# A change to a kernel

A Trainium2 kernel in raw Bass. Each change is traced through the code before it is run; then its result is given, and at the end why.

## The inputs

From the reference program:

~~~python
D_MODEL = 2048
BATCH = 1
SEQ = 256
DEPTH = 2
GRID_W = 64
CTX_LEN = 256
HEAD_DIM = 128
BLOCK = 128
ROPE_THETA = 10000.0
EPS = 1e-6
NEG_INF = -1e30
A_HEADS = 8
A_KV_HEADS = 2
A_GROUP = A_HEADS // A_KV_HEADS
WINDOW = 128
A_WIDTH = A_HEADS * HEAD_DIM
A_KV = A_KV_HEADS * HEAD_DIM
B_WIDTH = 1024
HYENA_ORDER = 2
HYENA_BANDS = 16
HYENA_EMB = 1 + 2 * HYENA_BANDS
HYENA_HID = 64
SHORT_CONV = 3
DECAY_TARGET = 1e-2
DECAY_MAX = abs(math.log(DECAY_TARGET)) / 0.3
DECAY_MIN = abs(math.log(DECAY_TARGET)) / 1.5
C_HEADS = 8
C_KV_HEADS = 2
C_GROUP = C_HEADS // C_KV_HEADS
C_WIDTH = C_HEADS * HEAD_DIM
C_KV = C_KV_HEADS * HEAD_DIM
M_HEADS = 8
Q_LORA = 512
KV_LORA = 256
NOPE_DIM = 128
ROPE_DIM = 64
V_DIM = 128
QK_DIM = NOPE_DIM + ROPE_DIM
M_WIDTH = M_HEADS * V_DIM
BRANCH = A_WIDTH + B_WIDTH
EVEN_SPLIT = (A_WIDTH, A_KV, A_KV, 3 * B_WIDTH, BRANCH)
ODD_SPLIT = (C_WIDTH, C_KV, C_KV, Q_LORA, KV_LORA, ROPE_DIM, BRANCH)
EVEN_IN = sum(EVEN_SPLIT)
~~~

The reference program's inputs, by name, type and shape:

~~~text
x: float32 [1, 256, 2048]
c: float32 [1, 2048]
ctx: float32 [1, 256, 2048]
c_ctx: float32 [2048]
ada_w: float32 [2, 2048, 6144]
ada_b: float32 [2, 6144]
norm_g: float32 [2, 2048]
w_out: float32 [2, 2048, 2048]
ev_w_in: float32 [1, 2048, 6656]
ev_qn_g: float32 [1, 128]
ev_kn_g: float32 [1, 128]
ev_sink: float32 [1, 8]
ev_conv_w: float32 [1, 3, 3072]
ev_conv_b: float32 [1, 3072]
hy_w1: float32 [1, 33, 64]
hy_b1: float32 [1, 64]
hy_f1: float32 [1, 64]
hy_w2: float32 [1, 64, 64]
hy_b2: float32 [1, 64]
hy_f2: float32 [1, 64]
hy_w3: float32 [1, 64, 4096]
hy_bias: float32 [1, 2, 1024]
od_w_in: float32 [1, 2048, 4416]
od_qn_g: float32 [1, 128]
od_kn_g: float32 [1, 128]
od_cq_g: float32 [1, 512]
od_ckv_g: float32 [1, 256]
od_wuq: float32 [1, 512, 1536]
od_wukv: float32 [1, 256, 2048]
od_mq_g: float32 [1, 192]
od_mk_g: float32 [1, 192]
~~~

## The kernel

This version passes the check below. Parts that the changes do not touch are left out, as marked.

~~~python
from contextlib import ExitStack
import numpy as np
import concourse.bass as bass
from concourse import mybir
ACT = mybir.ActivationFunctionType
ALU = mybir.AluOpType
AX = mybir.AxisListType
F32 = mybir.dt.float32
F32R = mybir.dt.float32r
P = 128
D = 2048
SEQ = 256
CTX = 256
T = SEQ + CTX
KT = D // P
# ... lines 16 to 19 left out
BW = 1024
# ... lines 21 to 56 left out
def token_columns(a):
    h = np.concatenate([a["x"][0], a["ctx"][0]], axis=0)
    return {"hT": np.ascontiguousarray(h.T.reshape(KT, P, T).transpose(1, 0, 2))}
def modulation_tiles(a):
# ... lines 61 to 63 left out
    return {"ada_first": np.ascontiguousarray(first).reshape(ADA_PIECES, P, 2048), "ada_rest": rest}
# ... lines 65 to 67 left out
def shape_constants():
# ... lines 69 to 99 left out
    c["core"] = np.concatenate(
# ... lines 101 to 120 left out
    deltas = np.linspace(hi, lo, BW, dtype=f32)
    dec = np.exp(-tn[:, None] * deltas[None, :]).astype(f32)
    c["decay"] = np.ascontiguousarray(dec.reshape(2, P, BW).transpose(1, 0, 2).reshape(P, 2 * BW))
# ... lines 124 to 127 left out
def sbuf_map(nc):
# ... lines 129 to 131 left out
    for region, size in (("U", 65536), ("HL", 32768), ("RAW", 16384), ("EX", 8192), ("ADA", 24576), ("S", 47104), ("C", 13824),
# ... lines 133 to 136 left out
    def put(name, region, offset, shape, dt=F32):
        t = nc.alloc_sbuf_tensor_at(name, shape, dt, offset=at[region] + offset)
        return t
    K = 1024
    b.xh = put("xh", "U", 0, [P, 2, KT, 256], F32R)
    b.xl = put("xl", "U", 32 * K, [P, 2, KT, 256], F32R)
    b.wh = put("wh", "HL", 0, [P, 2, D], F32R)
    b.wl = put("wl", "HL", 16 * K, [P, 2, D], F32R)
    b.raw = put("raw", "RAW", 0, [P, 2, D])
    b.ada_acc = put("ada_acc", "ADA", 0, [P, 2, 2, 1024])
    b.ada_w = put("ada_w", "ADA", 16 * K, [P, 2, 1024])
    b.core = put("core", "C", 0, [P, 3456])
# ... lines 149 to 164 left out
    b.rows = put("rows", "U", 0, [P, 3, P])
    b.mlpw = put("mlpw", "U", 2 * K, [64, 384])
    b.zpos, b.w1, b.w2 = b.mlpw[0:33, 0:256], b.mlpw[0:33, 256:320], b.mlpw[:, 320:384]
    b.mlp0 = put("mlp0", "U", 4 * K, [64, 256])
    b.mlp1 = put("mlp1", "U", 5 * K, [64, 256])
    b.mlp3 = put("mlp3", "U", 6 * K, [64, 256])
    b.w3 = [put(f"w3_{o}", "U", (8 + 16 * o) * K, [P, BW]) for o in range(2)]
    b.xsq = [put(f"xsq{h}", "U", (16 + 32 * h) * K, [P, 4, T]) for h in range(2)]
    b.decay = put("decay", "U", 40 * K, [P, 2, BW])
    b.flt = put("flt", "U", 56 * K, [P, 4, 512])
    b.kstage = put("kstage", "HL", 0, [P, 2, 4, 512])
# ... lines 176 to 184 stand in the diff
    b.arow = put("arow", "S", 38 * K, [P, 2, 512])
    b.sqrow = put("sqrow", "S", 42 * K, [P, 512])
    b.tap = put("tap", "S", 44 * K, [1, 512])
    b.inv_sum = put("inv_sum", "V", 3968, [P, 2, 8])
    b.hT = put("hT", "S", 0, [P, KT, T])
# ... lines 190 to 194 left out
    b.nu = put("nu", "EX", 0, [P, 2, T])
# ... lines 196 to 237 left out
    b.silu0 = put("silu0", "U", 60 * K, [P, 2, 256])
    b.qo = put("qo", "ADA", 0, [P, 16, 256])
    b.ckvh = put("ckvh", "ADA", 16 * K, [P, 2, T], F32R)
    b.ckvl = put("ckvl", "ADA", 20 * K, [P, 2, T], F32R)
# ... lines 242 to 244 left out
    b.vgqa = put("vgqa", "U", 16 * K, [P, KV, 4, HD])
    b.cq = put("cq", "U", 20 * K, [P, 4, 256])
    b.cqh = put("cqh", "U", 24 * K, [P, 4, 256], F32R)
    b.cql = put("cql", "U", 28 * K, [P, 4, 256], F32R)
    at_col = 0
    views = {}
    for name, width in (("ident", P), ("ones", P), ("batch", 256), ("pick", 8 * P), ("swap128", P), ("swap64", P),
                    ("blocks64", P), ("ch", 256), ("sh", 256), ("cr", 256), ("sr", 256), ("mask", 512)):
        views[name] = b.core[:, at_col:at_col + width]
# ... lines 254 to 260 left out
COL = {"ada_b": 0, "norm_g": 96, "conv_w": 128, "conv_b": 200, "ev_qn": 224, "ev_kn": 225, "od_qn": 226,
       "od_kn": 227, "cq": 228, "ckv": 232, "mq_n": 234, "mk_n": 235, "mq_r": 236, "mk_r": 237, "c": 238,
# ... lines 263 to 268 stand in the diff
def ada_both(chunk):
    layer, n = ADA_CHUNKS[chunk]
    return layer == 0 or n < 4
def ada_piece(nc, dve, b, s, p):
# ... lines 273 to 281 left out
    else:
# ... lines 283 to 285 left out
        ins = nc.vector.scalar_tensor_tensor(out=acc[:, 0, :], in0=w, scalar=b.cond[:, k, 0:1], in1=acc[:, 0, :],
# ... lines 287 to 295 left out
    else:
        dve.wait_ge(s.ada_used, p)
        ins = nc.vector.scalar_tensor_tensor(out=acc[:, 1, :], in0=w, scalar=b.cond[:, k, 1:2], in1=acc[:, 1, :],
# ... lines 299 to 314 left out
        last = nc.vector.tensor_reduce(b.ada_part[:, v, :], acc[:, v, :].rearrange("p (n i) -> p n i", i=32), AX.X, ALU.add,
                                       apply_transpose=True)
# ... lines 317 to 324 left out
        last = nc.tensor.matmul(bank[32 * c:32 * c + 32, 0:8 * vecs].rearrange("p (v j) -> p v j", v=vecs),
                                b.quads[:], part[:, c], start=True, stop=True)
    last.then_inc(s.ada_summed, 1)
def ada_store(nc, dve, b, s, bank, chunk):
# ... lines 329 to 332 left out
    nc.vector.tensor_tensor(
        b.ada[:, layer, 0:vecs, 8 * n:8 * n + 8], bank[:, 0:8 * vecs].rearrange("p (v j) -> p v j", v=vecs),
# ... lines 335 to 344 stand in the diff
            return f, STAGE_TICK.index(tick - first)
    return None
def rows_kept(kind, n):
    order = []
    for tick in range(ADA_PIECES):
        if filter_stage(tick) is not None and filter_stage(tick)[1] == 1:
            order.append(("filter", filter_stage(tick)[0]))
        if tick == SQUARE_TICK + 2:
            order.append(("square", 0))
        if tick % 4 == 3:
            order.append(("ada", tick // 4))
    return order.index((kind, n)) + 1
# ... lines 357 to 380 stand in the diff
    def _(pool):
        for o in range(2):
            for side in range(2):
# ... lines 384 to 393 stand in the diff
                    s.k_out, 16)
# ... lines 395 to 413 stand in the diff
            pe.wait_ge(s.row_kept, rows_kept("ada", grp))
# ... lines 415 to 419 left out
        def square_sums(k):
            pe.wait_ge(s.x_squared, k + 1)
            strip = slice(32 * (k % 4), 32 * (k % 4) + 32)
            nc.tensor.matmul(ps[1][strip, :], b.ones[:, 0:32], b.xsq[k % 8 // 4][:, k % 4, :], start=(k < 4), stop=(k >= KT - 4),
                             skip_group_check=True).then_inc(s.x_summed, 1)
        def filters(f, stage):
            o, c = f // 2, f % 2
            if stage == 0:
                if f == 0:
                    pe.wait_ge(s.flt_in, 80)
                    pe.wait_ge(s.mlp_arg, 2)
                    pe.wait_ge(s.curved, 4)
                for n, i in enumerate((0, 2, 1, 3)):
                    if f > 0:
# ... lines 434 to 437 left out
            if stage == 1:
# ... lines 439 to 442 left out
                last.then_inc(s.flt_sum, 1)
            if stage == 2:
                pe.wait_ge(s.row_kept, rows_kept("filter", f))
                nc.tensor.matmul(ps[5][0:1, :], b.quads[:, 0:1], b.sabs[:], start=True, stop=True)
# ... lines 447 to 453 stand in the diff
                        last = nc.tensor.matmul(ps[2 + m // 2], b.lag[:, h, m * P:(m + 1) * P], b.flt_d[:, h, :],
                                                start=(h == 0), stop=(h == 1))
                    last.then_inc(s.k_mm, 1)
            if stage == 3:
                pe.wait_ge(s.flt_sd, 3 * f + 3)
                for m in (0, 2):
# ... lines 460 to 462 left out
                    last.then_inc(s.k_mm, 1)
        pe.wait_ge(s.cond_ready, 2)
        for tick in range(ADA_PIECES):
# ... lines 466 to 473 left out
            if tick in (SQUARE_TICK + 1, SQUARE_TICK + 2):
                for k in range(8 * (tick - SQUARE_TICK) - 8, 8 * (tick - SQUARE_TICK)):
                    square_sums(k)
            if tick == SQUARE_TICK + 3:
# ... lines 478 to 482 left out
            if tick == SQUARE_TICK + 4:
# ... lines 484 to 488 left out
            if tick in PAIR_TICK:
# ... lines 490 to 493 left out
                for k in PAIR_TICK[tick]:
# ... lines 495 to 501 left out
    @blk.scalar
    def _(act):
# ... lines 504 to 511 left out
        def keep_spectra(f, parts):
            for m in parts:
                act.wait_ge(s.k_mm, 4 * f + (m // 2 + 1 if m % 2 else 2 + m // 2 + 1))
                if f >= 2:
                    act.wait_ge(s.k_out, 32 * f)
                a.activation(b.kstage[:, f % 2, m, :], ps[2 + m // 2 if m % 2 else 4 + m // 2], ACT.Copy).then_inc(
                    s.k_scaled, 1)
        def shift(j):
            act.wait_ge(s.ada_stored, 3 * (j + 1))
            for k in range(4 * j, 4 * j + 4):
                act.wait_ge(s.norm_scaled, k + 1)
                if k >= 2:
                    act.wait_ge(s.norm_high, k - 1)
                    act.wait_ge(s.norm_low, k - 1)
                for v in range(2):
                    a.activation(b.nu[:, k % 2, 256 * v:256 * v + 256], b.hT[:, k, 256 * v:256 * v + 256], ACT.Identity,
                                 scale=b.gain[:, v, k:k + 1], bias=b.ada[:, 0, v, k:k + 1]).then_inc(s.norm_shifted, 1)
# ... lines 529 to 540 stand in the diff
                    act.wait_ge(s.flt_used, 4 * f + (1, 3, 2, 4)[i])
                    if f > 0:
                        act.wait_ge(s.flt_sum, 2 * f)
                    a.activation(b.flt_abs[:, i, :], b.flt[:, i, :], ACT.Abs).then_inc(s.flt_abs, 1)
            if filter_stage(tick) is not None:
                f, stage = filter_stage(tick)
                if stage == 1:
                    act.wait_ge(s.flt_sum, 2 * f + 1)
                    a.activation(b.sabs[:], ps[4], ACT.Copy).then_inc(s.row_kept, 1)
                if stage == 3:
                    keep_spectra(f, (1, 3))
            if tick == SQUARE_TICK + 2:
                act.wait_ge(s.x_summed, KT)
                a.activation(b.sqrow[:], ps[1], ACT.Copy).then_inc(s.row_kept, 1)
            if tick == SQUARE_TICK + 3:
# ... lines 556 to 573 stand in the diff
        v = nc.vector
        own = [0]
        def chain(ins):
            own[0] += 1
            ins.then_inc(s.dve0, 1)
# ... lines 579 to 585 stand in the diff
        dve.wait_ge(s.condt_in, 1)
        dve.wait_ge(s.curved, 1)
        chain(v.tensor_scalar(b.condt[:], b.condt[:], 0.5, 0.5, ALU.mult, ALU.add))
# ... lines 589 to 591 left out
        v.tensor_copy(b.condw[:, :, 0:2], b.cond[:]).then_inc(s.cond_ready, 1)
        def sine_argument(bank, bias, freq):
# ... lines 594 to 596 left out
            chain(v.tensor_scalar(b.mlp0[:], bank, b.cols[0:64, bias:bias + 1], b.cols[0:64, freq:freq + 1],
                                  ALU.add, ALU.mult))
            chain(v.tensor_scalar(b.mlp1[:], b.mlp0[:], 1.0 / (2 * np.pi), ROUND_MAGIC, ALU.mult, ALU.add))
            chain(v.tensor_scalar(b.mlp1[:], b.mlp1[:], -ROUND_MAGIC, None, ALU.add))
            for part in (c1, c2, c3):
                chain(v.scalar_tensor_tensor(out=b.mlp0[:], in0=b.mlp1[:], scalar=-part, in1=b.mlp0[:],
# ... lines 603 to 608 left out
        def filters(f, stage):
            o, c = f // 2, f % 2
            if stage == 0:
                for i in (0, 2, 1, 3):
                    dve.wait_ge(s.flt_mm, 4 * f + (1, 3, 2, 4)[i])
                    if f > 0:
                        dve.wait_ge(s.flt_abs, 4 * f)
                        dve.wait_ge(s.flt_sd, 3 * f)
                    else:
                        dve.wait_ge(s.flt_in, 80)
                    ins = v.tensor_tensor(b.flt[:, i, :], ps[2 + (0, 2, 1, 3)[i]], b.decay[:, i % 2, 512 * c:512 * c + 512],
                                          ALU.mult)
                    if i == 2:
                        chain(ins)
                        v.memset(b.flt[0:1, i, :], 0.0).then_inc(s.flt_used, 1)
# ... lines 624 to 626 left out
                if f > 0:
                    dve.wait_ge(s.k_mm, 4 * f)
                v.tensor_tensor(b.flt_d[:], b.flt[:, 0:2, :], b.flt[:, 2:4, :], ALU.subtract).then_inc(s.flt_sd, 1)
# ... lines 630 to 640 stand in the diff
            j, shifts = divmod(grp, 2)
            dve.wait_ge(s.ada_summed, grp + 1)
            at = 4 * j if shifts else KT + 4 * j
            turned = ps[6].rearrange("p (i q w) -> p w i q", i=4, q=4)[:, 0:2]
            chain(v.tensor_reduce(b.ada[:, 0, :, at:at + 4], turned, AX.X, ALU.add))
# ... lines 646 to 653 left out
        def split(j):
            for k in range(4 * j, 4 * j + 4):
                u = b.nu[:, k % 2, :].rearrange("p (v t) -> p v t", v=2)
                dve.wait_ge(s.norm_shifted, 2 * (k + 1))
                if k == 8:
                    dve.wait_ge(s.flt_mm, 16)
                    dve.wait_ge(s.flt_abs, 16)
                v.tensor_copy(b.xh[:, :, k, :], u).then_inc(s.norm_high, 1)
                dve.wait_ge(s.norm_high, k + 1)
                v.tensor_tensor(b.xl[:, :, k, :], u, b.xh[:, :, k, :].bitcast(F32), ALU.subtract).then_inc(s.norm_low, 1)
        for tick in range(ADA_PIECES):
# ... lines 665 to 668 left out
            if tick == SQUARE_TICK + 3:
                dve.wait_ge(s.norm_root, 1)
                v.reciprocal(b.nri[:, 0:4], b.nrs[:, 0:4]).then_inc(s.norm_rstd, 1)
# ... lines 672 to 684 stand in the diff
    pool.wait_ge(made, count)
    if n > 0:
        pool.wait_ge(s.squares_summed, n)
    x = b.hT[:, n, :]
# ... lines 689 to 694 left out
def norm_block(nc, blk, b, s, ps, g, t):
    @blk.sync
    def _(sp):
        load_raw(sp, b, s, t + 2, *l1_weights(g, 2))
# ... lines 699 to 704 stand in the diff
        for j in range(4):
            nc.tensor.matmul(ps[6][:, j:j + 1], b.nsum[:, j * P:(j + 1) * P], b.ones[:, 0:1], start=(j == 0), stop=False,
                             skip_group_check=True)
        pe.wait_ge(s.x_squared, KT + 1)
        for j in range(4):
            last = nc.tensor.matmul(ps[6][:, j:j + 1], b.hres[:, 0, j * P:(j + 1) * P], b.ones[:, 0:1], start=False,
                                    stop=True, skip_group_check=True)
        last.then_inc(s.norm_summed, 1)
        pe.wait_ge(s.norm_rstd, 3)
        for j in range(4):
            last = nc.tensor.matmul(ps[7][:, j * P:(j + 1) * P], b.nri[:, j:j + 1].to_broadcast([P, P]), b.ident,
                                    start=True, stop=True)
        last.then_inc(s.norm_spread, 1)
        pe.wait_ge(s.hi_done, t + 2)
        pe.wait_ge(s.lo_done, t + 2)
        for k in range(KT):
            for i in range(2 if k < KT - 4 else 1):
                last = pair_product(nc, pe, b, s, t, i, k, ps[i], KT + k + 1, KT + k + 1)
        last.then_inc(s.proj_done, 1)
        for k in range(KT - 4, KT):
            last = pair_product(nc, pe, b, s, t, 1, k, ps[1], KT + k + 1, KT + k + 1)
        last.then_inc(s.proj_done, 1)
    @blk.scalar
    def _(act):
        nc.scalar.activation(b.nrs[:, 4:5], b.small[:, 0:1], ACT.Sqrt)
        split_high(nc, act, b, s, t + 1)
        act.wait_ge(s.out_added, 2 * KT)
        nc.scalar.activation(b.hres[:, 0, :], b.hT[:, KT - 1, :], ACT.Square).then_inc(s.x_squared, 1)
        act.wait_ge(s.norm_summed, 2)
        nc.scalar.activation(b.nrs[:, 0:4], ps[6][:, 0:4], ACT.Sqrt, scale=1.0 / D, bias=b.small[:, 0:1]).then_inc(
            s.norm_root, 1)
        for k in range(KT):
            act.wait_ge(s.norm_scaled, KT + k + 1)
            if k >= 2:
                act.wait_ge(s.norm_high, KT + k - 1)
                act.wait_ge(s.norm_low, KT + k - 1)
            for v in range(2):
# ... lines 742 to 750 stand in the diff
        v = nc.vector
        gains = b.cols[:, COL["norm_g"] + KT:COL["norm_g"] + 2 * KT]
        v.scalar_tensor_tensor(out=b.gain[:], in0=b.ada[:, 1, :, KT:2 * KT], scalar=1.0,
                               in1=gains.unsqueeze(1).to_broadcast([P, 2, KT]), op0=ALU.add, op1=ALU.mult).then_inc(
                                   s.norm_rstd, 1)
        split_low(nc, dve, b, s, t + 1)
        dve.wait_ge(s.norm_root, 2)
        v.reciprocal(b.nri[:, 0:4], b.nrs[:, 0:4]).then_inc(s.norm_rstd, 1)
        dve.wait_ge(s.norm_spread, 2)
        for k in range(KT + 2):
            if k < KT:
                if k >= 4:
                    dve.wait_ge(s.norm_shifted, 2 * KT + 2 * (k - 3))
                v.tensor_tensor(b.ntmp[:, k % 4, :], b.hT[:, k, :], ps[7], ALU.mult).then_inc(s.norm_scaled, 1)
            if k >= 2:
                j = k - 2
                dve.wait_ge(s.norm_high, KT + j + 1)
                v.tensor_tensor(b.xl[:, :, j, :], b.nu[:, j % 2, :].rearrange("p (v t) -> p v t", v=2),
                                b.xh[:, :, j, :].bitcast(F32), ALU.subtract).then_inc(s.norm_low, 1)
        split_low(nc, dve, b, s, t + 2, KT * 64)
# ... lines 771 to 780 left out
def split_high(nc, act, b, s, t, width=D):
    act.wait_ge(s.raw_landed[t % 2], 16 * (t // 2 + 1))
    if t >= 2:
        act.wait_ge(s.proj_done, t - 1)
    if width == D // 2:
        nc.scalar.activation(halves(b.wh[:, t % 2, :]), twice(b.raw[:, t % 2, 0:width]), ACT.Copy).then_inc(s.hi_done, 1)
        return
    nc.scalar.activation(b.wh[:, t % 2, 0:width], b.raw[:, t % 2, 0:width], ACT.Copy).then_inc(s.hi_done, 1)
def split_low(nc, dve, b, s, t, width=D):
    dve.wait_ge(s.hi_done, t + 1)
    if width == D // 2:
        nc.vector.tensor_tensor(halves(b.wl[:, t % 2, :]), twice(b.raw[:, t % 2, 0:width]),
                                halves(b.wh[:, t % 2, :]).bitcast(F32), ALU.subtract).then_inc(s.lo_done, 1)
        return
    nc.vector.tensor_tensor(b.wl[:, t % 2, 0:width], b.raw[:, t % 2, 0:width],
                            b.wh[:, t % 2, 0:width].bitcast(F32), ALU.subtract).then_inc(s.lo_done, 1)
def pair_product(nc, pe, b, s, t, i, k, bank, high, low):
# ... lines 798 to 800 left out
    pe.wait_ge(s.norm_high, high)
    nc.tensor.matmul(out, wh[:, k, :], b.xh[:, :, k, :], start=(k == 0), stop=False)
    nc.tensor.matmul(out, wl[:, k, :], b.xh[:, :, k, :], start=False, stop=False)
    pe.wait_ge(s.norm_low, low)
    return nc.tensor.matmul(out, wh[:, k, :], b.xl[:, :, k, :], start=False, stop=(k == KT - 1))
def product(nc, pe, b, s, t, bank, first=0, count=2, ready=None):
# ... lines 807 to 811 left out
    if ready is not None:
        pe.wait_ge(s.lo_done, t + 1)
        for k in range(KT):
            pe.wait_ge(ready[0], k + 1)
            nc.tensor.matmul(out, wh[:, k, :], b.xh[:, seg, k, :], start=(k == 0), stop=False)
            nc.tensor.matmul(out, wl[:, k, :], b.xh[:, seg, k, :], start=False, stop=False)
# ... lines 818 to 821 left out
    for k in range(KT):
        nc.tensor.matmul(out, wh[:, k, :], b.xh[:, seg, k, :], start=(k == 0), stop=False)
        nc.tensor.matmul(out, wh[:, k, :], b.xl[:, seg, k, :], start=False, stop=False)
    pe.wait_ge(s.lo_done, t + 1)
    for k in range(KT):
        last = nc.tensor.matmul(out, wl[:, k, :], b.xh[:, seg, k, :], start=False, stop=(k == KT - 1))
# ... lines 828 to 859 left out
def layer0_block(nc, blk, b, s, banks, ps, g):
# ... lines 861 to 863 left out
    @blk.sync
    def _(sp):
        sp.wait_ge(s.ada_summed, ADA_GROUPS)
        sp.wait_ge(s.norm_shifted, 2 * KT)
        sp.dma_start(b.fwd[:], g.fwd.rearrange("p (a c) -> p a c", a=4)).then_inc(s.core_in, 16)
        sp.dma_start(b.inv[:], g.inv.rearrange("p (a c) -> p a c", a=4)).then_inc(s.core_in, 16)
        sp.dma_start(b.core[:, 4 * P:3456], g.core[:, 4 * P:3456]).then_inc(s.core_in, 16)
# ... lines 871 to 904 left out
    @blk.gpsimd
    def _(pool):
        pool.wait_ge(s.ada_pe_used, ADA_PIECES)
# ... lines 908 to 931 left out
    @blk.tensor
    def _(pe):
# ... lines 934 to 940 left out
            last.then_inc(s.zT, 1)
# ... lines 942 to 948 stand in the diff
            for q in range(4):
# ... lines 950 to 1076 left out
    @blk.scalar
    def _(act):
        a = nc.scalar
        def drain(i):
# ... lines 1081 to 1094 left out
            elif kind == "norm":
# ... lines 1096 to 1105 left out
                for half in range(2):
                    here, there = (slice(64 * h, 64 * h + 64) for h in (half, 1 - half))
                    a.activation(b.qsw[here, n % 2, :], bank[there, 0:256], ACT.Copy).then_inc(s.kept, 1)
                gain = COL["ev_qn"] if j else COL["ev_kn"]
                a.activation(b.qk[kv][:, j, :], bank, ACT.Copy, scale=b.cols[:, gain:gain + 1]).then_inc(s.kept, 1)
# ... lines 1111 to 1114 left out
                a.activation(b.sq[:, n % 2, :], bank, ACT.Square).then_inc(s.drained_act, 1)
            elif kind == "v":
                act.wait_ge(s.roped, 5 * ((i - A0) // 10) + 1)
                a.activation(b.vpre[:], bank, ACT.Copy).then_inc(s.drained_act, 1)
# ... lines 1119 to 1125 left out
        def ztok(z):
# ... lines 1127 to 1129 left out
            for c in range(2):
                a.activation(b.ztok[:, :, c * P:(c + 1) * P], ps[4 + c].rearrange("p (t c) -> p t c", t=4),
                             ACT.Copy).then_inc(s.ztok_ready, 1)
        def odd_halves(f):
            for c in range(2):
# ... lines 1135 to 1137 left out
                a.activation(b.odd[:, c], view2v(ps[(6, 2)[c]][:, 256:512]), ACT.Copy).then_inc(s.odd_kept_half, 1)
# ... lines 1139 to 1151 left out
        def copy_probT(u):
# ... lines 1153 to 1156 left out
            a.activation(b.probT[:, 0:2 * half, :], banks[:, 4:4 + half, :].rearrange("p b (k t) -> p (b k) t", k=2),
                         ACT.Copy).then_inc(s.probT_ready, 1)
        for i in range(L0_TILES):
            if i > 0:
                split_high(nc, act, b, s, t0 + i + 1)
# ... lines 1162 to 1167 left out
            if 0 <= kv < KV and r == 2:
                act.wait_ge(s.vT, kv + 1)
                a.activation(b.vtok[:, kv], ps[4].rearrange("p (t d) -> p t d", t=4), ACT.Copy).then_inc(
# ... lines 1171 to 1176 left out
            if 0 <= kv < KV and r == 6:
                act.wait_ge(s.ssq_mm, 6 * kv + 5)
                a.activation(b.sq[:, 0, :], ps[7], ACT.Copy).then_inc(s.rs_step, 1)
# ... lines 1180 to 1189 left out
    @blk.vector
    def _(dve):
# ... lines 1192 to 1263 left out
        def rope(kv, j):
            n = 5 * kv + j
            lat = b.qk[kv][:, j, 0:256]
# ... lines 1267 to 1273 stand in the diff
            v.tensor_tensor(lat, lat, b.ch, ALU.mult).then_inc(s.rope_cos, 1)
            dve.wait_ge(s.rope_sin, n + 1)
# ... lines 1276 to 1324 left out
        for i in range(L0_TILES):
            if i > 0:
                split_low(nc, dve, b, s, t0 + i + 1)
# ... lines 1328 to 1400 left out
def out_block(nc, blk, b, s, banks, ps, g, layer, t0):
# ... lines 1402 to 1404 left out
    @blk.sync
    def _(sp):
        def h_load(j):
            if j >= 2:
                sp.wait_ge(s.out_added, done(segs * (j - 1)))
            sp.dma_start(b.hres[:, j % 2, 0:width], (g.hT, g.hres_d)[layer][:, j, 0:width]).then_inc(
# ... lines 1411 to 1435 left out
    if layer == 0:
        @blk.gpsimd
        def _(pool):
            for i in range(OUT_TILES):
                for p in out_pieces(i):
                    ada_load(pool, b, s, g.ada_rest, p)
                if i > 0:
                    sum_squares(nc, pool, b, s, i - 1, s.out_added, 2 * i)
    @blk.tensor
    def _(pe):
        def to_tokens(j):
            grp = j // 4
            pe.wait_ge(s.out_added, done(j + 1))
            if j % 4 == 0 and grp >= 2:
                pe.wait_ge(s.out_copied, 2 * (grp - 1))
            for r in range(2):
                last = nc.tensor.transpose(ps[2 + 2 * (grp % 2) + r][:, P * (j % 4):P * (j % 4) + P],
                                           b.hT[:, j, P * r:P * r + P], b.ident)
            last.then_inc(s.out_turned, 1)
        for i in range(OUT_TILES):
            if layer == 0 and i in (7, 15):
                ada_columns(nc, pe, b, s, ps[7], 6 + i // 8)
            if i >= 2:
                pe.wait_ge(s.out_added, done(segs * (i - 1)))
            elif layer:
                pe.wait_ge(s.odd_drained, len(FILLS))
            product(nc, pe, b, s, t0 + i, ps[i % 2], first=layer, count=segs,
                    ready=((s.out_o_high, s.odd_o_high)[layer], (s.out_o_low, s.odd_o_low)[layer]) if i == 0 else None)
            if layer == 1 and i >= 1:
                to_tokens(i - 1)
        if layer == 1:
            to_tokens(OUT_TILES - 1)
    @blk.scalar
    def _(act):
        def copy_out(grp):
            act.wait_ge(s.out_turned, 4 * (grp + 1))
            if grp >= 2:
                act.wait_ge(s.out_tok_out[grp % 2], 16)
            for r in range(2):
                nc.scalar.activation(b.otok[:, grp % 2, r, :], ps[2 + 2 * (grp % 2) + r], ACT.Copy).then_inc(
                    s.out_copied, 1)
        if layer == 0:
            for k in range(KT):
                act.wait_ge(s.out_o_in[k % ORING], 16 * (k // ORING + 1))
                nc.scalar.activation(b.xh[:, :, k, :], b.orow[:, k % ORING, :].rearrange("p (v t) -> p v t", v=2),
                                     ACT.Copy).then_inc(s.out_o_high, 1)
        for i in range(OUT_TILES):
            if i + 1 < OUT_TILES or layer == 0:
                split_high(nc, act, b, s, t0 + i + 1)
            if layer == 1 and i >= 4 and i % 4 == 0:
                copy_out(i // 4 - 1)
        if layer == 1:
            copy_out(3)
    @blk.vector
    def _(dve):
        if layer == 0:
            for k in range(KT):
                dve.wait_ge(s.out_o_high, k + 1)
                nc.vector.tensor_tensor(b.xl[:, :, k, :], b.orow[:, k % ORING, :].rearrange("p (v t) -> p v t", v=2),
                                        b.xh[:, :, k, :].bitcast(F32), ALU.subtract).then_inc(s.out_o_low, 1)
        for i in range(OUT_TILES):
            if i + 1 < OUT_TILES or layer == 0:
                split_low(nc, dve, b, s, t0 + i + 1)
            if layer == 0 and i in (7, 15):
                ada_store(nc, dve, b, s, ps[7], 6 + i // 8)
            dve.wait_ge(s.proj_done, t0 + i + 1)
            dve.wait_ge(s.out_res_in[i % 2], 16 * (i // 2 + 1 + KT // 2 * layer))
            for v in range(segs):
                cols = slice(256 * v, 256 * v + 256)
                nc.vector.scalar_tensor_tensor(out=b.hT[:, i, cols], in0=ps[i % 2][:, cols],
                                               scalar=b.ada[:, layer, v, 32 + i:33 + i], in1=b.hres[:, i % 2, cols],
                                               op0=ALU.mult, op1=ALU.add).then_inc(s.out_added, 1)
            if layer == 0:
                for p in out_pieces(i):
                    ada_piece(nc, dve, b, s, p)
# ... lines 1511 to 1542 left out
FILLS = [f for i in range(L1_TILES) for f in l1_slot(i)]
# ... lines 1544 to 1571 left out
def l1_weights(g, i):
    kind, n, _ = l1_slot(i)[0]
# ... lines 1574 to 1598 left out
def layer1_block(nc, blk, b, s, banks, ps, g, t0):
    width = lambda i: D if i == L1_TILES else l1_weights(g, i)[1][0] * l1_weights(g, i)[1][1]
    @blk.sync
    def _(sp):
        for i in range(L1_TILES):
            src, shape = l1_weights(g, i)
            if i < 3:
                continue
            if shape[0] == 4:
                load_pair(sp, b, s, t0 + i, src, g.od_wuq, l1_slot(i)[0][1])
            else:
                load_raw(sp, b, s, t0 + i, src, shape)
        for i in range(2):
            load_raw(sp, b, s, t0 + L1_TILES + i, out_weights(g, 1, i), (KT, P))
    @blk.tensor
    def _(pe):
        def fill(i, m):
            kind, n, _ = FILLS[m]
# ... lines 1617 to 1674 left out
        def swap(m):
            kind, n, _ = FILLS[m]
# ... lines 1677 to 1750 left out
    @blk.scalar
    def _(act):
# ... lines 1753 to 1755 left out
        def drain(m):
# ... lines 1757 to 1763 left out
            if kind == "gate":
# ... lines 1765 to 1770 left out
                a.activation(silu[:, 1, :], bank, ACT.Copy).then_inc(s.odd_drained, 1)
# ... lines 1772 to 1777 left out
            if kind not in NORMED:
                a.activation(l1_place(b, kind, n), bank, ACT.Copy).then_inc(s.odd_drained, 1)
                return
            a.activation(l1_place(b, kind, n), bank, ACT.Copy).then_inc(s.odd_kept, 1)
# ... lines 1782 to 1784 left out
            a.activation(b.sq1[:, q % 2, 0:width], bank, ACT.Square).then_inc(s.odd_drained, 1)
# ... lines 1786 to 1802 left out
        def copy_probT(u):
# ... lines 1804 to 1806 left out
            a.activation(b.probT1[:], banks[:, 4:6, :].rearrange("p b (k t) -> p (b k) t", k=2),
                         ACT.Copy).then_inc(s.odd_probT, 1)
        def keep_output(u):
            act.wait_ge(s.odd_pv, u + 1)
            a.activation(b.qo[:, u, :], ps[6][:, 0:256], ACT.Copy).then_inc(s.odd_out, 1)
        def gated_high(n):
            act.wait_ge(s.odd_silu, n + 1)
            a.activation(b.xh[:, 1, n, :], b.qo[:, n, :], ACT.Copy).then_inc(s.odd_o_high, 1)
        for i in range(L1_TILES):
# ... lines 1816 to 1820 left out
            if i > 1:
                split_high(nc, act, b, s, t0 + i + 1, width(i + 1))
            for m in range(FIRST_FILL[i], FIRST_FILL[i + 1]):
# ... lines 1824 to 1829 left out
                if fill_is(m - 2, ("ckv", "cq")) and closes_norm(m - 2):
                    kind = FILLS[m - 2][0]
                    for k in range(2 if kind == "ckv" else 4):
                        act.wait_ge(s.odd_normed, count_fills(m - 2, NORMED))
                        if kind == "ckv":
                            a.activation(b.ckvh[:, k, :], b.ckv[:, k, :], ACT.Copy).then_inc(s.ckv_high, 1)
                        else:
                            a.activation(b.cqh[:, k, :], b.cq[:, k, :], ACT.Copy).then_inc(s.cq_high, 1)
                if fill_is(m - 3, ("kr",)):
                    act.wait_ge(s.odd_roped, 1)
                    act.wait_ge(s.odd_zeroed, 1)
                    for r in range(2):
                        rows = slice(64 * r, 64 * r + 64)
                        a.activation(b.kr[rows, r, :], b.krpre[rows, :], ACT.Copy).then_inc(s.odd_kr, 1)
            if i == 6:
                for kv in range(KV):
                    act.wait_ge(s.odd_vT, kv + 1)
                    a.activation(b.vgqa[:, kv], ps[4 + kv].rearrange("p (t d) -> p t d", t=4), ACT.Copy).then_inc(
# ... lines 1848 to 1857 left out
    @blk.vector
    def _(dve):
# ... lines 1860 to 1882 left out
        def rotate(m):
            kind, n, _ = FILLS[m]
# ... lines 1885 to 1916 left out
        def gated_low(n):
            dve.wait_ge(s.odd_o_high, n + 1)
            v.tensor_tensor(b.xl[:, 1, n, :], b.qo[:, n, :], b.xh[:, 1, n, :].bitcast(F32), ALU.subtract).then_inc(
                s.odd_o_low, 1)
        v.memset(b.kr[:], 0.0).then_inc(s.odd_zeroed, 1)
        for i in range(L1_TILES):
            if i > 1:
                split_low(nc, dve, b, s, t0 + i + 1, width(i + 1))
# ... lines 1925 to 1954 left out
def semaphores(nc, ctx):
    s = Plan()
    def sem(name):
        return ctx.enter_context(nc.semaphore(name))
# ... lines 1959 to 1965 stand in the diff
    s.ada_used = sem("ada_used")
# ... lines 1967 to 1974 left out
    s.core_in = sem("core_in")
# ... lines 1976 to 1983 left out
    s.exped = sem("exped")
# ... lines 1985 to 1991 stand in the diff
    s.flt_used = sem("flt_used")
    s.gated_out = [sem(f"gated_out{i}") for i in range(2)]
    s.gated_ready = sem("gated_ready")
# ... lines 1995 to 2001 stand in the diff
    s.k_out = sem("k_out")
# ... lines 2003 to 2011 left out
    s.norm_high = sem("norm_high")
# ... lines 2013 to 2017 left out
    s.norm_shifted = sem("norm_shifted")
# ... lines 2019 to 2075 left out
    s.rows_in = sem("rows_in")
# ... lines 2077 to 2088 left out
    s.x_squared = sem("x_squared")
    s.x_summed = sem("x_summed")
    s.x_in = sem("x_in")
# ... lines 2092 to 2094 left out
def dram_tensors(nc, aps, out):
    g = Plan()
    g.ada_first = aps["ada_first"]
    g.ada_rest = aps["ada_rest"]
    g.core = aps["core"]
# ... lines 2100 to 2103 left out
    g.hy_bias = aps["hy_bias"]
# ... lines 2105 to 2114 left out
    g.hT = aps["hT"]
# ... lines 2116 to 2121 left out
def hybrid_backbone(nc, g):
    b = sbuf_map(nc)
    with ExitStack() as ctx:
        banks = ctx.enter_context(nc.psum_tensor("banks", [P, 8, 512], F32))
        ps = [banks[:, i, :] for i in range(8)]
        s = semaphores(nc, ctx)
        blk = ctx.enter_context(nc.Block())
        start_block(nc, blk, b, s, ps, g)
        layer0_block(nc, blk, b, s, banks, ps, g)
        out_block(nc, blk, b, s, banks, ps, g, 0, OUT0)
        norm_block(nc, blk, b, s, ps, g, T1)
        layer1_block(nc, blk, b, s, banks, ps, g, T1)
        out_block(nc, blk, b, s, banks, ps, g, 1, T1 + L1_TILES)
INPUTS = ("x", "c", "ctx", "c_ctx", "ada_w", "ada_b", "norm_g", "w_out", "ev_w_in", "ev_qn_g", "ev_kn_g", "ev_sink",
          "ev_conv_w", "ev_conv_b", "hy_w1", "hy_b1", "hy_f1", "hy_w2", "hy_b2", "hy_f2", "hy_w3", "hy_bias",
          "od_w_in", "od_qn_g", "od_kn_g", "od_cq_g", "od_ckv_g", "od_wuq", "od_wukv", "od_mq_g", "od_mk_g")
def kernel(x, c, ctx, c_ctx, ada_w, ada_b, norm_g, w_out, ev_w_in, ev_qn_g, ev_kn_g, ev_sink, ev_conv_w, ev_conv_b,
           hy_w1, hy_b1, hy_f1, hy_w2, hy_b2, hy_f2, hy_w3, hy_bias, od_w_in, od_qn_g, od_kn_g, od_cq_g, od_ckv_g,
# ... lines 2140 to 2142 left out
    given = (x, c, ctx, c_ctx, ada_w, ada_b, norm_g, w_out, ev_w_in, ev_qn_g, ev_kn_g, ev_sink, ev_conv_w, ev_conv_b,
             hy_w1, hy_b1, hy_f1, hy_w2, hy_b2, hy_f2, hy_w3, hy_bias, od_w_in, od_qn_g, od_kn_g, od_cq_g, od_ckv_g,
# ... lines 2145 to 2160 left out
~~~

## The check

Each version is built for the chip and then run in the instruction-level simulator with its race detector on. The run must end, and the outputs must be finite and agree with the reference within bounds. A version can fail by a data race, a semaphore race, a deadlock, NaN or inf, wrong values, a read of memory that it has not written, or a refusal by the build. The simulator fills memory that was never written with NaN and refuses most reads of bytes that still belong to an earlier tile. The race detector takes semaphore waits and drains, with what follows from them, as order. Queue order serves between TensorE's matmuls and transposes, except in the row-tile case below; on another engine it does not order a compute instruction's write after an earlier compute instruction's read, whatever the distance. It also counts as data races, when nothing orders them, two engines on one PSUM bank and 32-partition quadrant, reads included; two matmuls from different row tiles of one tiling mode into one bank and quadrant; and two Pool instructions in which different Q7 cores both read or both write the same 16 partitions, the cores being counted from each operand's start partition. A wait on an engine's compute instruction covers its earlier compute instructions. Most reads of SBUF or PSUM bytes last written under another tensor's name are refused, padding included.

## Change 1, to the kernel above

~~~diff
--- before.py
+++ after.py
@@ -176,9 +176,11 @@
     b.flt_s = put("flt_s", "HL", 16 * K, [P, 2, 512])
     b.flt_d = put("flt_d", "HL", 20 * K, [P, 2, 512])
     b.flt_abs = put("flt_abs", "HL", 24 * K, [P, 4, 512])
-    b.hybias = put("hybias", "RAW", 8 * K, [1, 2, BW])
+    b.hybias = put("hybias", "C", 10 * K, [1, 512])
     b.lag = put("lag", "EX", 4 * K, [P, 2, 512])
-    b.ada_ring = put("ada_ring", "ADA", 0, [P, 3, 4, 512])
+    ring = [put(f"ada_ring{i}", "ADA", 8 * i * K, [P, 2048]) for i in range(3)] + [put("ada_ring3", "C", 2 * K, [P, 2048])]
+    b.ada_ring = [r[:].rearrange("p (h k n) -> p h k n", h=2, k=2) for r in ring]
+    b.ada_ring.append(put("ada_ring4", "U", 12 * K, [P, 2, 4096])[:, :, 0:1024].rearrange("p h (k n) -> p h k n", k=2))
     b.condw = put("condw", "S", 32 * K, [P, KT, 32])
     b.mlp2 = put("mlp2", "S", 34 * K, [P, 256])
     b.sabs = put("sabs", "S", 36 * K, [P, 512])
@@ -263,6 +265,7 @@
        "c_ctx": 254, "b1": 270, "f1": 271, "b2": 272, "f2": 273, "ev_qn_sw": 274, "ev_kn_sw": 275, "od_qn_sw": 276,
        "od_kn_sw": 277}
 ADA_PIECES = 32
+ADA_RING = 5
 ADA_GROUPS = 8
 ADA_GROUP_STORES = 12
 ADA_CHUNKS = [(0, 4), (0, 5)] + [(1, n) for n in range(6)]
@@ -335,10 +338,12 @@
         bias.unsqueeze(1).to_broadcast([P, vecs, 8]), ALU.add).then_inc(s.ada_stored, 1)
 FILTER_TICK = (1, 6, 11, 16)
 STAGE_TICK = (0, 2, 3, 4)
-SQUARE_TICK = 3
-SPLIT_TICK = 23
-PAIR_TICK = {25: (0, 1), 26: (2, 3), 27: (4, 5), 28: (6, 7), 29: (8, 9), 30: (10,), 31: (11,)}
-SCALE_TICK = {7: range(0, 6), 8: range(6, 12), 9: range(12, 16)}
+SQUARE_TICK = 7
+SPLIT_HIGH = {18: 0, 22: 1}
+SPLIT_LOW = {21: 0, 22: 1}
+SHIFT_TICK = {14: 0, 17: 1, 25: 2}
+PAIR_TICK = {23: (0, 1), 24: (2, 3), 25: (4, 5), 26: (6, 7), 27: (8, 9), 28: (10, 11)}
+SCALE_TICK = {11: range(0, 4), 12: range(4, 8), 13: range(8, 12), 15: range(12, 16)}
 def filter_stage(tick):
     for f, first in enumerate(FILTER_TICK):
         if tick - first in STAGE_TICK:
@@ -357,24 +362,22 @@
 def start_block(nc, blk, b, s, ps, g):
     @blk.sync
     def _(sp):
-        sp.dma_start(b.core[:, 0:4 * P], g.core[:, 0:4 * P]).then_inc(s.ident_in, 16)
+        sp.dma_start(b.core[:, 0:4 * P], g.core[:, 0:4 * P]).then_inc(s.rows_in, 16)
         sp.dma_start(b.rows[:], g.rows).then_inc(s.rows_in, 16)
         sp.dma_start(b.mlpw[:], g.mlpw).then_inc(s.rows_in, 16)
         for p in range(ADA_PIECES):
-            if p >= 3:
-                sp.wait_ge(s.ada_pe_used, p - 2)
-            sp.dma_start(b.ada_ring[:, p % 3].rearrange("p k n -> p (k n)"), g.ada_first[p]).then_inc(
-                s.ada_pe_landed[p % 3], 16)
+            if p >= ADA_RING:
+                sp.wait_ge(s.ada_pe_used, p - ADA_RING + 1)
+            sp.dma_start(b.ada_ring[p % ADA_RING], g.ada_first[p].rearrange("p (h k n) -> p h k n", h=2, k=2)).then_inc(
+                s.ada_pe_landed[p % ADA_RING], 16)
             if p == 2:
                 sp.dma_start(b.lag[:], g.lag.rearrange("p (a c) -> p a c", a=2)).then_inc(s.core_in, 16)
-                sp.dma_start(b.hybias[:], g.hy_bias).then_inc(s.core_in, 16)
                 sp.dma_start(b.sink[:], g.ev_sink.to_broadcast((P, HEADS))).then_inc(s.core_in, 16)
             if p == 12:
                 load_raw(sp, b, s, 0, l0_weights(g, 0), (KT, P))
-            if p == 20:
-                sp.wait_ge(s.flt_sd, 12)
+            if p == 16:
                 load_raw(sp, b, s, 1, l0_weights(g, 1), (KT, P))
-        sp.wait_ge(s.core_in, 48)
+        sp.wait_ge(s.core_in, 32)
         for i in (2, 3):
             load_raw(sp, b, s, i, l0_weights(g, i), (KT, P))
     @blk.gpsimd
@@ -384,10 +387,18 @@
                 pool.dma_start(b.w3[o][64 * side:64 * side + 64, :],
                                g.hy_w3[0, :, 2048 * o + BW * side:2048 * o + BW * side + BW]).then_inc(s.flt_in, 16)
         pool.dma_start(b.decay[:], g.decay.rearrange("p (a c) -> p a c", a=2)).then_inc(s.flt_in, 16)
+        def bias_row(f):
+            if f > 0:
+                pool.wait_ge(s.flt_sd, 3 * f)
+            pool.dma_start(b.hybias[:], g.hy_bias[:, f // 2, 512 * (f % 2):512 * (f % 2) + 512]).then_inc(s.flt_in, 16)
+        bias_row(0)
         for q in range(4):
+            pool.wait_ge(s.ada_pe_used, 2 + q)
             pool.dma_start(b.hT[:, 4 * q:4 * q + 4, :], g.hT[:, 4 * q:4 * q + 4, :]).then_inc(s.x_in, 16)
         for f in range(4):
             o, c = f // 2, f % 2
+            if f < 3:
+                bias_row(f + 1)
             pool.wait_ge(s.k_scaled, 4 * (f + 1))
             for h in range(2):
                 pool.dma_start(g.kf_d[2 * c + h, :, o], b.kstage[:, f % 2, :, 256 * h:256 * h + 256]).then_inc(
@@ -395,19 +406,18 @@
         pool.wait_ge(s.k_out, 128)
     @blk.tensor
     def _(pe):
-        pe.wait_ge(s.ident_in, 16)
-        pe.wait_ge(s.rows_in, 32)
+        pe.wait_ge(s.rows_in, 48)
         nc.tensor.transpose(ps[6][:, 0:128], b.rows[:, 0, :], b.ident)
         nc.tensor.transpose(ps[6][:, 128:238], b.rows[0:110, 1, :], b.ident[0:110, 0:110])
         nc.tensor.transpose(ps[6][:, 238:278], b.rows[0:40, 2, :], b.ident[0:40, 0:40]).then_inc(s.colsT, 1)
         nc.tensor.matmul(ps[2][0:64, 0:256], b.w1, b.zpos, start=True, stop=True).then_inc(s.mlp_mm, 1)
         def ada_matmuls(p):
             grp, r = divmod(p, 4)
-            pe.wait_ge(s.ada_pe_landed[p % 3], 16 * (p // 3 + 1))
+            pe.wait_ge(s.ada_pe_landed[p % ADA_RING], 16 * (p // ADA_RING + 1))
             if r == 0 and grp > 0:
                 pe.wait_ge(s.row_kept, rows_kept("ada", grp - 1))
             for q in range(4):
-                last = nc.tensor.matmul(ps[7][32 * q:32 * q + 32, :], b.condw[:, 4 * r + q, :], b.ada_ring[:, p % 3, q, :],
+                last = nc.tensor.matmul(ps[7][32 * q:32 * q + 32, :], b.condw[:, 4 * r + q, :], b.ada_ring[p % ADA_RING][:, q // 2, q % 2, :],
                                         start=(r == 0), stop=(r == 3), skip_group_check=True)
             last.then_inc(s.ada_pe_used, 1)
         def ada_turn(grp):
@@ -447,7 +457,7 @@
                 for i in range(4):
                     last = nc.tensor.transpose(ps[4][:, P * i:P * i + P], b.sabs[:, P * i:P * i + P], b.ident)
                 last.then_inc(s.flt_sum, 1)
-                pe.wait_ge(s.core_in, 48)
+                pe.wait_ge(s.core_in, 32)
                 pe.wait_ge(s.flt_sd, 3 * f + 2)
                 for m in (1, 3):
                     for h in range(2):
@@ -529,12 +539,6 @@
         for tick in range(ADA_PIECES):
             if tick > 0 and filter_stage(tick - 1) is not None and filter_stage(tick - 1)[1] == 3:
                 keep_spectra(filter_stage(tick - 1)[0], (0, 2))
-            if tick in (SQUARE_TICK, SQUARE_TICK + 1):
-                act.wait_ge(s.x_in, 64)
-                for k in range(8 * (tick - SQUARE_TICK), 8 * (tick - SQUARE_TICK) + 8):
-                    if k >= 8:
-                        act.wait_ge(s.x_summed, k - 7)
-                    a.activation(b.xsq[k % 8 // 4][:, k % 4, :], b.hT[:, k, :], ACT.Square).then_inc(s.x_squared, 1)
             if tick > 0 and filter_stage(tick - 1) is not None and filter_stage(tick - 1)[1] == 0:
                 f = filter_stage(tick - 1)[0]
                 for i in (0, 2, 1, 3):
@@ -556,18 +560,23 @@
                 act.wait_ge(s.norm_summed, 1)
                 a.activation(b.nrs[:, 0:4], ps[1][:, 0:4], ACT.Sqrt, scale=1.0 / D, bias=b.small[:, 0:1]).then_inc(
                     s.norm_root, 1)
-            if tick % 8 == 1 and tick > 8:
-                shift(tick // 8 - 1)
+            if tick in SHIFT_TICK:
+                shift(SHIFT_TICK[tick])
             if tick % 4 == 3:
                 grp = tick // 4
                 act.wait_ge(s.ada_pe_used, tick + 1)
                 if grp >= 2:
                     act.wait_ge(s.ada_summed, grp - 1)
                 a.activation(b.arow[:, grp % 2], ps[7], ACT.Copy).then_inc(s.row_kept, 1)
-            if tick == SPLIT_TICK:
-                act.wait_ge(s.k_out, 128)
-                split_high(nc, act, b, s, 0)
-                split_high(nc, act, b, s, 1)
+            if tick in (SQUARE_TICK, SQUARE_TICK + 1):
+                act.wait_ge(s.x_in, 64)
+                for k in range(8 * (tick - SQUARE_TICK), 8 * (tick - SQUARE_TICK) + 8):
+                    if k >= 8:
+                        act.wait_ge(s.x_summed, k - 7)
+                    a.activation(b.xsq[k % 8 // 4][:, k % 4, :], b.hT[:, k, :], ACT.Square).then_inc(s.x_squared, 1)
+            if tick in SPLIT_HIGH:
+                act.wait_ge(s.k_out, 96 + 32 * SPLIT_HIGH[tick])
+                split_high(nc, act, b, s, SPLIT_HIGH[tick])
         shift(3)
     @blk.vector
     def _(dve):
@@ -579,7 +588,7 @@
             dve.wait_ge(s.dve0, own[0])
         chain(v.memset(b.small[:, 0:1], EPS))
         chain(v.memset(b.condw[:], 0.0))
-        dve.wait_ge(s.ident_in, 16)
+        dve.wait_ge(s.rows_in, 48)
         chain(v.tensor_reduce(b.quads[:], b.ident.rearrange("p (a j) -> p j a", a=4), AX.X, ALU.add))
         dve.wait_ge(s.colsT, 1)
         v.tensor_copy(b.cols[:, 0:278], ps[6][:, 0:278]).then_inc(s.condt_in, 1)
@@ -630,11 +639,11 @@
                 v.tensor_tensor(b.flt_s[:], b.flt[:, 0:2, :], b.flt[:, 2:4, :], ALU.add).then_inc(s.flt_sd, 1)
             if stage == 2:
                 dve.wait_ge(s.flt_sum, 2 * (f + 1))
-                dve.wait_ge(s.core_in, 48)
+                dve.wait_ge(s.flt_in, 80 + 16 * (f + 1))
                 turned = ps[4].rearrange("p (i q w) -> p i q w", i=4, q=4)[:, :, :, 0]
                 chain(v.tensor_reduce(b.inv_sum[:, o, 4 * c:4 * c + 4], turned, AX.X, ALU.add))
                 chain(v.reciprocal(b.inv_sum[:, o, 4 * c:4 * c + 4], b.inv_sum[:, o, 4 * c:4 * c + 4]))
-                chain(v.tensor_tensor(b.tap[:], ps[5][0:1, :], b.hybias[:, o, 512 * c:512 * c + 512], ALU.mult))
+                chain(v.tensor_tensor(b.tap[:], ps[5][0:1, :], b.hybias[:], ALU.mult))
                 dve.wait_ge(s.flt_sd, 3 * f + 2)
                 v.tensor_tensor(b.flt_s[0:1, 0, :], b.flt_s[0:1, 0, :], b.tap[:], ALU.add).then_inc(s.flt_sd, 1)
         def modulation(grp):
@@ -672,13 +681,15 @@
             for k in SCALE_TICK.get(tick, ()):
                 dve.wait_ge(s.norm_spread, 1)
                 v.tensor_tensor(b.hT[:, k, :], b.hT[:, k, :], ps[0], ALU.mult).then_inc(s.norm_scaled, 1)
-            if tick % 8 == 1 and tick > 8:
-                split(tick // 8 - 1)
-            if tick == SPLIT_TICK:
-                split_low(nc, dve, b, s, 0)
-                split_low(nc, dve, b, s, 1)
+            if tick in SHIFT_TICK:
+                split(SHIFT_TICK[tick])
+            if tick in SPLIT_LOW:
+                if SPLIT_LOW[tick] == 0:
+                    dve.wait_ge(s.k_mm, 16)
+                    dve.wait_ge(s.flt_sum, 8)
+                split_low(nc, dve, b, s, SPLIT_LOW[tick])
         modulation(ADA_GROUPS - 1)
-        dve.wait_ge(s.core_in, 48)
+        dve.wait_ge(s.core_in, 32)
         chain(v.tensor_scalar(b.nsink[:], b.sink[:], -1.0, None, ALU.mult))
         split(3)
 def sum_squares(nc, pool, b, s, n, made, count):
@@ -699,6 +710,12 @@
         sp.wait_ge(s.out_added, 2 * KT)
         sp.dma_start(g.hres_d[:, :, 0:256], b.hT[:, :, 0:256]).then_inc(s.h_out, 16)
         sp.wait_ge(s.h_out, 16)
+    @blk.gpsimd
+    def _(pool):
+        for k in range(KT):
+            pool.wait_ge(s.norm_shifted, 2 * KT + 2 * (k + 1))
+            nc.gpsimd.tensor_copy(b.xh[:, :, k, :], b.nu[:, k % 2, :].rearrange("p (v t) -> p v t", v=2)).then_inc(
+                s.norm_high, 1)
     @blk.tensor
     def _(pe):
         pe.wait_ge(s.squares_summed, KT - 1)
@@ -742,9 +759,6 @@
                 nc.scalar.activation(b.nu[:, k % 2, 256 * v:256 * v + 256], b.ntmp[:, k % 4, 256 * v:256 * v + 256],
                                      ACT.Identity, scale=b.gain[:, v, k:k + 1],
                                      bias=b.ada[:, 1, v, k:k + 1]).then_inc(s.norm_shifted, 1)
-            act.wait_ge(s.norm_shifted, 2 * KT + 2 * (k + 1))
-            nc.scalar.activation(b.xh[:, :, k, :], b.nu[:, k % 2, :].rearrange("p (v t) -> p v t", v=2),
-                                 ACT.Copy).then_inc(s.norm_high, 1)
         split_high(nc, act, b, s, t + 2, KT * 64)
     @blk.vector
     def _(dve):
@@ -942,7 +956,7 @@
         def forward(f):
             pe.wait_ge(s.ztok_ready, 2 * (f + 1))
             if f == 0:
-                pe.wait_ge(s.core_in, 96)
+                pe.wait_ge(s.core_in, 80)
             else:
                 pe.wait_ge(s.mixed, 2 * f)
             z = b.ztok[:].rearrange("p (v h) c -> p v h c", h=2)
@@ -1267,7 +1281,7 @@
             swapped = b.qsw[:, n % 2, :]
             gain = COL["ev_qn_sw"] if j else COL["ev_kn_sw"]
             if n == 0:
-                dve.wait_ge(s.core_in, 96)
+                dve.wait_ge(s.core_in, 80)
             dve.wait_ge(s.kept, 3 * n + 3)
             v.scalar_tensor_tensor(out=swapped, in0=swapped, scalar=b.cols[:, gain:gain + 1], in1=b.sh, op0=ALU.mult,
                                    op1=ALU.mult).then_inc(s.rope_sin, 1)
@@ -1959,7 +1973,7 @@
     s.ada_folded = sem("ada_folded")
     s.ada_landed = [sem(f"ada_landed{i}") for i in range(2)]
     s.ada_lat = sem("ada_lat")
-    s.ada_pe_landed = [sem(f"ada_pe_landed{i}") for i in range(3)]
+    s.ada_pe_landed = [sem(f"ada_pe_landed{i}") for i in range(ADA_RING)]
     s.ada_pe_used = sem("ada_pe_used")
     s.ada_stored = sem("ada_stored")
     s.ada_summed = sem("ada_summed")
@@ -1985,7 +1999,6 @@
     s.flt_abs = sem("flt_abs")
     s.folded = sem("folded")
     s.flt_in = sem("flt_in")
-    s.flt_inv = sem("flt_inv")
     s.flt_mm = sem("flt_mm")
     s.flt_sd = sem("flt_sd")
     s.flt_sum = sem("flt_sum")
@@ -1995,7 +2008,6 @@
     s.row_kept = sem("row_kept")
     s.h_out = sem("h_out")
     s.hi_done = sem("hi_done")
-    s.ident_in = sem("ident_in")
     s.inverted = sem("inverted")
     s.joined = sem("joined")
     s.k_mm = sem("k_mm")
~~~

### Trace

1. The hunks in order.
 - sbuf_map: `hybias` goes from RAW+8K `[1,2,BW]` to C+10K `[1,512]`. `ada_ring` becomes five views: three in ADA, one at C+2K, one at U+12K.
 - Constants: `ADA_RING = 5`, and new SQUARE, SPLIT, SHIFT, PAIR and SCALE ticks.
 - start_block sync: the first core load now counts on `rows_in`. The ring goes five deep, the bias load goes, raw 1 is loaded at p == 16, and `core_in` goes from 48 to 32.
 - start_block gpsimd: `bias_row` loads counted on `flt_in`, and `hT` loads paced by `ada_pe_used`.
 - tensor: `rows_in` 48, ring indexing, `core_in` 32.
 - scalar: squares move to the end of a tick; shift and split_high get new ticks.
 - vector: `rows_in` 48, stage 2 waits on `flt_in`, the tap operand is `b.hybias[:]`, and split and split_low get new ticks.
 - norm_block: Pool, not ScalarE, writes `xh`.
 - layer0: `core_in` 96 becomes 80. Semaphores `ident_in` and `flt_inv` go.

2. Space and overlap. Ring 0 to 2 fill ADA exactly (3 x 8K = 24576). Ring 3 is C bytes 2K to 10K; `core[:, 0:4 * P]` is 0 to 2K and `hybias` 10K to 12K, inside 13824. Ring 4 is a `[P,2,4096]` tensor from U+12K to U+44K, but the slice uses only 12K–16K and 28K–32K. `w3` holds 8K–12K and 24K–28K, `xsq0` 16K–24K, `decay` 40K–48K, `xsq1` 48K–56K and `flt` 56K–64K. No live bytes meet.

3. Do later users overwrite ring 3, ring 4 or `hybias` early? The rest of core is loaded after `sp.wait_ge(s.ada_summed, ADA_GROUPS)`, which follows PE's last reads, and after `norm_shifted` 2*KT, which follows the tap read through the norm_high waits. Ring 4's bytes are `xh` rows k = 12 to 15, written only in `split(3)`, after `modulation(ADA_GROUPS - 1)` has waited `ada_summed` 8. Closed.

4. Ring trips. p = 0 to 4 load with no wait. p = 5 waits `ada_pe_used` 1 and refills slot 0, and PE waits `ada_pe_landed[0]` 32. p = 31 goes to slot 1 after 27 uses (pieces 0 to 26, the last on that slot being 26). One semaphore per slot, so the counts are exact. Views are `[P,2,2,512]` and the matmul takes `[:, q // 2, q % 2, :]`, which is columns 512q. Sound.

5. `rows_in`: three loads, all 48 waited by PE and VectorE. Among printed lines nobody still waits 32. `core_in`: lag and sink make 32, and three in layer 0 make 80; SP waits 32 before leaving start_block, so later loads cannot help that wait. Sound.

6. `flt_in`. The gpsimd queue issues four `w3` loads and `decay`, each `.then_inc(s.flt_in, 16)`: 80. Then `bias_row(0)` skips its `if f > 0` wait and issues `pool.dma_start(b.hybias[:], ...).then_inc(s.flt_in, 16)`. So 96 can be in flight at once. The consumers are unchanged: PE has `pe.wait_ge(s.flt_in, 80)` at f == 0 stage 0, and VectorE has `dve.wait_ge(s.flt_in, 80)` before reading `b.decay`.
 Can 80 be met without all five first loads? The bias row's 16 plus 64 from any four others gives 80, with one `w3` half or `decay` still landing. The same holds for partial counts.

7. Does queue order close that? The Trainium skill's DMA page says a DMA's increments come from up to 16 engines finishing independently, that two in-flight DMAs sharing a semaphore can let an earlier wait pass, and that SDMA engines do not order transfers among themselves. All six are on Pool's queue with no wait between. The bias row is one 2 KiB partition against 256 KiB `w3` halves.
 Does another wait cover the loads? PE also waits `mlp_arg` 2 and `curved` 4, which concern the MLP. The `hT` loads wait `ada_pe_used`, but come after the bias row and do not hold it back. No printed line requires 96 before the f = 0 reads. The suspicion stands: the wait of 80 can be met by different increments, and the reads of `w3` and `decay` lose their order.

8. The later `flt_in` waits. Stage 2 waits 80 + 16*(f+1): 96 at f = 0, when exactly six loads exist. `bias_row(1)` waits `flt_sd` 3, which VectorE raises after its f = 0 tap read, so the seventh load cannot help 96. f = 3 waits 144 of 144. These are exact; only the 80 is short.

9. Squares. Ticks 7 and 8 on ScalarE, sums on PE at 8 and 9. Tick 7 puts ada 1's `row_kept` before the squares, so PE tick 8 (r = 0) is free to go on. The second eight wait `x_summed` 1 to 8 from PE tick 8. `rows_kept` order: filter 0, ada 0, ada 1, filter 1 (tick 8), square (9), ada 2 and so on, as ScalarE emits. No cycle seen.

10. Splits. `split_high(0)` at tick 18 waits `k_out` 96: kstage slot 0 was last used by f = 2, and f = 3's stores need `k_scaled` 16, which comes later, so 96 means all of f = 0 to 2. `wh` slot 0 is kstage slot 0's bytes. Slot 1 waits 128. `split_low` waits `k_mm` 16 and `flt_sum` 8, which cover the PE reads of `flt_s`, `flt_d` and `flt_abs`. Raw slot 1 no longer shares bytes with `hybias`. Closed.

11. Shift and scale. Scaling ends for k < 12 at tick 13, so shift(0) at 14 and shift(1) at 17 find their rows. split(2) at 25 has its `flt_mm` 16 wait. Pair k = 8 is at tick 27, after it. The waits inside the pair tick are left out.

12. norm_block Pool copy. SBUF to SBUF, so legal in memory. It waits `norm_shifted` 2*KT + 2*(k+1); ScalarE reuses a `nu` slot only after `norm_high` and `norm_low` of k - 2. The old PE readers of `xh` precede `norm_spread`, on which the chain hangs. All copies start at partition 0. Closed.

13. Weighing. The only open fault is step 6, met at the first filter stage. It holds on the printed counts whatever the timing, since 96 can be outstanding against a wait of 80. The unordered `w3` and `decay` reads are its consequence, so a semaphore race is the likeliest first report, with a data race second. A pass would need a detector that treats the Pool DMA queue as completing in order.

Verdict before the run: it fails with a semaphore race (chance of passing: 14 in 100).

### Result

The version failed with a semaphore race.

~~~text
SemaphoreRace: PE (I-294) waits for semaphore $134 flt_in >= 80, which can be met by Pool (I-239) (incremented it to 16), Pool (I-240) (incremented it to 32), Pool (I-241) (incremented it to 48), Pool (I-242) (incremented it to 64), Pool (I-243) (incremented it to 80) and also by Pool (I-240) (incremented it to 32), Pool (I-241) (incremented it to 48), Pool (I-242) (incremented it to 64), Pool (I-243) (incremented it to 80), Pool (I-244) (incremented it to 96): on hardware the wait may pass after either.
~~~

## Trying a fix

Step 6 found this: the wait `flt_in >= 80` on PE (I-294) can be met by I-239 to I-243 or by I-240 to I-244, the sixth load being `bias_row(0)`. VectorE's wait of 80 has the same slip. The patch makes both count all six loads, 96.

~~~diff
--- before.py
+++ after.py
@@ -437,5 +437,5 @@
             if stage == 0:
                 if f == 0:
-                    pe.wait_ge(s.flt_in, 80)
+                    pe.wait_ge(s.flt_in, 96)
                     pe.wait_ge(s.mlp_arg, 2)
                     pe.wait_ge(s.curved, 4)
@@ -625,5 +625,5 @@
                         dve.wait_ge(s.flt_sd, 3 * f)
                     else:
-                        dve.wait_ge(s.flt_in, 80)
+                        dve.wait_ge(s.flt_in, 96)
                     ins = v.tensor_tensor(b.flt[:, i, :], ps[2 + (0, 2, 1, 3)[i]], b.decay[:, i % 2, 512 * c:512 * c + 512],
                                           ALU.mult)
~~~

Six loads give exactly 96, so neither wait can pass with one missing. `bias_row(1)` waits `flt_sd` 3, which VectorE raises after both waits, since its products wait for PE's `flt_mm`; a seventh load cannot help. The sixth load waits for nothing, so no cycle arises. The main risk is a second fault behind this one, in the moved ticks or the Pool copy, whose neighbouring lines are partly left out. Chance of passing: 77 in 100.

The patched version passed the check.

The run confirms that a count of 96 at both waits passes the check; it was not run on a chip. Both hunks ran together, so neither is proven alone. The patch cures the fault and keeps the whole change. The f = 0 filters now also wait for the bias row, which they first need at stage 2. A separate semaphore for the bias rows would avoid that.

## Why change 1 failed

The deciding rule is the detector's, for a wait for at least a count: an increment that the wait did not count, and that can help to meet it in place of what it counted, is safe only when it is ordered after the wait, or after the increments that the wait counted. The bias row's was ordered after neither. Before the change, only five loads counted on `flt_in`, so 80 meant all of them.

A chip is exposed too: the Trainium skill's DMA page says DMAs are unordered across engines and that a shared semaphore's wait can pass before an earlier DMA has landed, so PE could multiply by stale `w3`.

The trace in hindsight. The forecast was right, and step 6 decided it. Step 7 tied it to the skill's rule on shared DMA semaphores, and step 8 showed that the stage 2 waits of 96 to 144 are exact.

Step 12 holds on the printed lines: the old PE readers of `xh` are the previous block's products, which precede `norm_spread` in PE's order; the Pool copies hang on it through `norm_scaled` and `norm_shifted`.

The patched version differs from the failing one only in the two waits, so its pass clears the ring, split, square and Pool copy doubts of steps 3, 4 and 9 to 12 for the checker. Step 11 rested partly on left-out pair waits.

To carry over. When an increment is added to a semaphore that existing waits already count on, check each of those waits again. Where the new one can help to meet a wait in place of the increments it was written for, the wait still shows that these have come only if it counts the new one too, or if the new one is ordered after the wait or after those increments.
